# Trunk layer with norms, causal convolution, window pooling and gated feed-forward

A Trainium2 kernel in Tile, and a series of changes to it. Each change is traced through the code, then its result is given.

The kernel walks 2116 token columns in three blocks of 704, 704 and 708, with channels on the 128 partitions in `KC` = 8 chunks. Products with the weights run on TensorE in float32r, each fp32 operand split into a high and a low part, with `gemm` issuing three matmuls per 128-row chunk and column range into a two-bank tile from `ppool` (4 slots). VectorE and ScalarE do norms, convolutions, gates and the splits, mostly in tiles of one tag in `spool` (52 slots), while weights stream through `wpool` by DMA. Most work is written as Python generators; `drip` and `force` use the time model in `Pace`, and `flush` runs pending posts to their end, which sets the order in which the generators emit instructions inside `tc.manual_schedule()`. Tile adds the semaphores, and `room` holds an unforced generator back until the `spool` tiles that Python still references, with those asked for, number at most `S_SLOTS - RESERVE`.

## The inputs

The reference program's inputs, by name, type and shape:

~~~text
x_prompt: float32 [1, 2048, 1024]
x_sample: float32 [8, 8, 1024]
state_conv: float32 [1, 8, 30, 1024]
state_pool: float32 [1, 8, 15, 1024]
state_ffn: float32 [1, 8, 2, 5632]
meta_tokens: float32 [16, 1024]
norm1_g: float32 [1, 1024]
w_in: float32 [1, 1024, 5120]
conv_dw: float32 [1, 31, 1024]
conv_b: float32 [1, 1024]
ln_g: float32 [1, 1024]
ln_b: float32 [1, 1024]
w_conv_out: float32 [1, 1024, 1024]
w_pool: float32 [1, 4, 256, 256]
pool_scale: float32 [1, 1024]
w_out: float32 [1, 1024, 1024]
norm2_g: float32 [1, 1024]
w_up: float32 [1, 1024, 5632]
ffn_dw: float32 [1, 3, 5632]
w_down: float32 [1, 2816, 1024]
final_g: float32 [1024]
~~~

## The kernel

This version passes the check below. Parts that the changes do not touch are left out, as marked.

~~~python
import sys
from contextlib import ExitStack
import concourse.bass as bass
import concourse.tile as tile
from concourse import mybir
from concourse._compat import with_exitstack
F32 = mybir.dt.float32
F32R = mybir.dt.float32r
I32 = mybir.dt.int32
AF = mybir.ActivationFunctionType
ALU = mybir.AluOpType
P = 128
D = 1024
KC = D // P
F = 2816
FC = F // P
CW = 31
HC = CW - 1
WINS = (2, 4, 8, 16)
HP = 15
NS = 8
TS = 8
NSAMP = NS * TS
N_META = 16
SEQ = 2048
NP_ALL = N_META + SEQ
EPS = 1e-6
MAGIC = float(0x5F3759DF)
NBLK = 3
SBLK = 2
SKIP = 12
TOT = NP_ALL + NSAMP - SKIP
_W = TOT // NBLK // 4 * 4
WIDTHS = [_W + 4 * (i >= NBLK - (TOT - NBLK * _W) // 4) for i in range(NBLK)]
assert sum(WIDTHS) == TOT and all(w % 4 == 0 for w in WIDTHS)
COL0 = [sum(WIDTHS[:i]) for i in range(NBLK)]
NPB = [w - (NSAMP if i == SBLK else 0) for i, w in enumerate(WIDTHS)]
WMAX = max(WIDTHS)
O_N1, O_N2, O_FG, O_CB, O_LG, O_LB, O_PS, O_DW = 0, 8, 16, 24, 32, 40, 48, 56
O_FD = O_DW + KC * CW
O_IC = O_FD + 2 * FC * 3
O_ID = O_IC + 4 * 16
NCST = O_ID + P
S_SLOTS = 52
S_COLS = max(HC + WMAX, WMAX + 2)
W_BUFS = 4
RAW_BUFS = 2
PLAIN = 3
MIX_GROUPS = (6, 6, 3, 3, 4)
MIX_ROOM = 4
F_GROUPS = (6, 5, 5, 6)
LEAD = 4
SURE = 2
LATE = 130.0
AHEAD = 4
RESERVE = 3
SLACK = 200.0
CALM = 2500.0
JOIN = 3
TURN = 1
OWN = 4
POOL_ORDER = (1, 0, 3, 2)
MIXED = (NBLK - 1,)
BOTH, FIRST, SECOND = (0, 1), (0,), (1,)
SPLIT = (FIRST, SECOND)
class Pace:
    def __init__(self):
        self.free = dict(pe=0.0, dve=0.0, act=0.0, pool=0.0, dma=0.0)
        self.log = {}
        self.ring = {}
    @staticmethod
    def span(ap):
        return ap.offset, ap.offset + 1 + sum((n - 1) * s for s, n in ap.ap[1:])
    def over(self, ap):
        lo, hi = self.span(ap)
        return [v for (a, b), v in self.log.get(ap.tensor.name, {}).items() if a < hi and lo < b]
    def ready(self, ap, eng=None):
        return max((v[0][0] + (LATE if v[0][1] != eng else 0.0) for v in self.over(ap)), default=0.0)
    def put(self, eng, cost, outs, ins, late=0.0):
        t = self.free[eng]
        for ap in ins:
# ... lines 82 to 97 left out
class Unit:
    def __init__(self, w, mm, post, needs, wait):
        self.w, self.mm, self.post, self.needs, self.wait = w, mm, post, needs, wait
        self.joined = self.mixed = False
class Weight:
    def __init__(self, key, src, n):
        self.key, self.src, self.n = key, src, n
        self.raw = self.both = None
        self.known = self.again = False
class Task:
    def __init__(self, name, gen):
        self.name, self.gen, self.done, self.cond, self.start, self.after = name, gen, False, None, 0, ()
@with_exitstack
def trunk(ctx: ExitStack, tc: tile.TileContext, A, O):
    nc = tc.nc
    cpool = ctx.enter_context(tc.tile_pool(name="cpool", bufs=1))
    spool = ctx.enter_context(tc.tile_pool(name="spool", bufs=S_SLOTS))
    wpool = ctx.enter_context(tc.tile_pool(name="wpool", bufs=W_BUFS))
    mpool = ctx.enter_context(tc.tile_pool(name="mpool", bufs=2))
    dpool = ctx.enter_context(tc.tile_pool(name="dpool", bufs=1, space=bass.MemoryType.DRAM))
    ppool = ctx.enter_context(tc.tile_pool(name="ppool", bufs=4, space=bass.MemoryType.PSUM))
    pace = Pace()
    uid = [0]
    def nm(s):
        uid[0] += 1
        return f"{s}_{uid[0]}"
    def S(cols, dt=F32, what="s"):
        assert cols <= S_COLS
        t = spool.tile([P, cols], dt, tag="s", name=nm(what))
        held.append(t)
        return t
    held = []
    def room(k):
        def ok():
            held[:] = [t for t in held if sys.getrefcount(t) > 3]
            return len(held) + k <= S_SLOTS - RESERVE
        if not ok():
            yield "room", ok
    def PSUM():
        return pace.alloc("ps", 4, ppool.tile([P, 2, 512], F32, tag="ps", name=nm("ps")))
    def size(ap):
        n = 1
        for d in ap.shape[1:]:
            n *= d
        return n
    def dve(out, fixed, rate=0.96):
        return max(size(out) / rate + fixed, 195.0)
    def tt(out, a, b, op):
        nc.vector.tensor_tensor(out=out, in0=a, in1=b, op=op)
        pace.put("dve", dve(out, 68 + 60 * (b.space == bass.MemoryType.PSUM)), [out], [a, b])
    def stt(out, a, s, b, op0, op1):
        nc.vector.scalar_tensor_tensor(out=out, in0=a, scalar=s, in1=b, op0=op0, op1=op1)
        pace.put("dve", dve(out, 68 if isinstance(s, float) else 129), [out], [a, b])
    def ts(out, a, s1, s2, op0, op1=None):
        if op1 is None:
            nc.vector.tensor_scalar(out=out, in0=a, scalar1=s1, scalar2=None, op0=op0)
        else:
            nc.vector.tensor_scalar(out=out, in0=a, scalar1=s1, scalar2=s2, op0=op0, op1=op1)
        pace.put("dve", dve(out, 130, 1.92), [out], [a])
    def act(out, a, func, **kw):
        nc.scalar.activation(out, a, func, **kw)
        ptr = sum(not isinstance(v, float) for v in kw.values())
        pace.put("act", size(out) / 1.2 + 93 + 93 * ptr + 51 * (a.space == bass.MemoryType.PSUM), [out], [a])
    def pcopy(out, a):
        nc.gpsimd.tensor_copy(out, a)
        pace.put("pool", 220.0, [out], [a])
    def load(out, src):
        nc.sync.dma_start(out=out, in_=src)
        pace.put("dma", size(out) * P * 4 / 340.0, [out], [], late=2000.0)
    def load_later(out, src):
        nc.gpsimd.dma_start(out=out, in_=src)
        move = size(out) * P * 4 / 340.0
        pace.put("pool", 600.0, [out], [], late=2000.0 + move)
        pace.free["dma"] += move
    def store(dst, src, last=False):
        (nc.sync if last else nc.gpsimd).dma_start(out=dst, in_=src)
        move = size(src) * P * 4 / 340.0
        pace.put("pool", 600.0, [], [src], late=2000.0 + move)
        pace.free["dma"] += move
    def mm(out, lhsT, rhs, start, stop, rate=1.0, again=False):
        nc.tensor.matmul(out, lhsT=lhsT, rhs=rhs, start=start, stop=stop, skip_group_check=again)
        pace.put("pe", size(out) * rate / 2.4 + (15.5 if rate == 1.0 else 2.5), [out], [lhsT, rhs])
    cst = cpool.tile([P, NCST], F32, tag="cst", name="cst")
    half = cpool.tile([P, O_FD - O_LG], F32, tag="half", name="half")
    ones = cpool.tile([P, P], F32, tag="ones", name="ones")
    ones_r = ones.bitcast(F32R)
    ahist = cpool.tile([P, KC, HC], F32, tag="ahist", name="ahist")
    phist = cpool.tile([P, KC, HP], F32, tag="phist", name="phist")
    hhist = [cpool.tile([P, KC, 2], F32R, tag=f"hhist{i}", name=f"hhist{i}") for i in range(2)]
    uhist = cpool.tile([P, 2 * FC, 2], F32, tag="uhist", name="uhist")
    def col(o):
        return cst[:, o : o + 1]
    def hcol(o):
        return half[:, o - O_LG : o - O_LG + 1]
    def lead(b):
        return SKIP if b == 0 else 0
    def hw(b):
        return WIDTHS[b] // 2
    def hx(b):
        return (WIDTHS[b] + lead(b)) // 2
    def cols(b, ts_):
        return ts_[0] * hw(b), (ts_[-1] + 1) * hw(b)
    def sb(ap, b, ts_):
        c0, c1 = cols(b, ts_)
        return ap[:, c0:c1].rearrange("p (a c) -> p a c", a=len(ts_))
    def ps_of(ps, b, ts_, off=0):
        return ps[:, : len(ts_), off : off + hw(b)]
    def sx(ap, b, ts_):
        return ap[:, ts_[0] * hx(b) : (ts_[-1] + 1) * hx(b)].rearrange("p (a c) -> p a c", a=len(ts_))
    def px_of(ps, b, ts_):
        return ps[:, : len(ts_), : hx(b)]
    R = {}
# ... lines 210 to 213 left out
    wstate = {"load": 0, "split": 0, "done": 0, "raws": 0, "first": 0}
    def known(key):
        if key[0] != "dn":
            return kept.get(key)
        _, c, f0, f1 = key
        done = kept.get(("dn", c), (None, ()))
        return done[0][:, :, f0 * P : f1 * P] if all(f in done[1] for f in range(f0, f1)) else None
    def keep(key, n):
        if key[0] == "dn":
            _, c, f0, f1 = key
            if ("dn", c) not in kept:
                kept["dn", c] = dpool.tile([P, 2, F], F32, tag=f"keep_{len(kept)}", name=f"keep_{len(kept)}"), set()
            kept["dn", c][1].update(range(f0, f1))
            return known(key)
        kept[key] = dpool.tile([P, 2, n], F32, tag=f"keep_{len(kept)}", name=f"keep_{len(kept)}")
        return kept[key]
    def w_stores(upto):
        while stores and stores[0] <= upto:
            q = wq[stores.pop(0)]
            store(keep(q.key, q.n), q.both.bitcast(F32))
    def w_loads():
        while wstate["load"] < min(len(wq), wstate["first"] + LEAD):
            q = wq[wstate["load"]]
            q.known = known(q.key) is not None
            if q.known and wstate["load"] >= wstate["first"] + LEAD - 1:
                break
            if not q.known and wstate["raws"] >= wstate["done"] + RAW_BUFS:
                break
            w_stores(wstate["load"] - W_BUFS)
            q.both = pace.alloc("wb", W_BUFS, wpool.tile([P, 2, q.n], F32R, tag="wb", name=nm("wb")))
            if q.known:
                load(q.both.bitcast(F32), known(q.key))
            else:
                q.raw = pace.alloc("raw", RAW_BUFS, wpool.tile([P, q.n], F32, tag="raw", name=nm("raw"), bufs=RAW_BUFS))
                load(q.raw, q.src)
                wstate["raws"] += 1
            wstate["load"] += 1
    def w_split(i):
        q = wq[i]
        while q.raw is None and not q.known:
            yield "cond", lambda: q.raw is not None or q.known
        if q.known:
            return
        hi, lo = q.both[:, 0, :], q.both[:, 1, :]
# ... lines 258 to 266 left out
        w_stores(i - 1)
    def w_start(first):
        wstate["first"] = first
        w_loads()
        while wstate["split"] < min(len(wq), first + LEAD):
            j = wstate["split"]
            wsplits[j] = Task(("w", j), w_split(j))
            wstate["split"] += 1
    def w_ahead(i, first):
        w_start(first)
        split_upto(min(i + SURE, first + LEAD - 1))
    def split_upto(i):
        for j in sorted(wsplits):
            if j <= i:
                t = wsplits.pop(j)
                while not t.done:
                    step(t, True)
    def gemm(ps, w, pairs, rng, woff=0):
        wh, wl = w.both[:, 0, :], w.both[:, 1, :]
        last = len(pairs) - 1
        for k, (xh, xl) in enumerate(pairs):
            w0 = woff + k * P
            for i, (c0, c1) in enumerate(rng):
                o = ps[:, i, : c1 - c0]
                rh, rl = (x[i] if isinstance(x, tuple) else x[:, c0:c1] for x in (xh, xl))
                mm(o, wl[:, w0 : w0 + P], rh, k == 0, False)
                mm(o, wh[:, w0 : w0 + P], rl, False, False)
                mm(o, wh[:, w0 : w0 + P], rh, False, k == last)
            yield
    def rng(b, ts_, halo=0, rows="own"):
        h = hx(b) if rows == "all" else hw(b)
        o = lead(b) if rows == "h" else 0
        return [(o + t * h, o + (t + 1) * h + halo) for t in ts_]
    def at(ap, late=0.0):
        return "at", pace.ready(ap) + late
    def rsums(acc, n):
        ps = PSUM()
        k = 1 if n <= 512 else 2
        for t in range(k):
            mm(ps[:, t, : n // k], ones, acc[:, t * (n // k) : (t + 1) * (n // k)], True, True, 4.0)
        return ps[:, :k, : n // k]
    def rstd_ps(src, n, late=0.0):
        acc = yield from sumsq(src, n)
        yield at(acc, late)
        halves = 1 if n <= 512 else 2
        h = n // halves
        cuts = [(t, c) for t in range(halves) for c in [*range(0, h - P + 1, P)] + [h - P] * (h % P > 0)]
        k = len(cuts)
        ps = PSUM()
        for j, (t, c) in enumerate(cuts):
            mm(ps[:, 0, j : j + 1], acc[:, t * h + c : t * h + c + P], ones[:, :1], True, True, 260.0)
        del acc
        yield at(ps, late)
        w = mpool.tile([P, 4, 6], F32, tag="rs", name=nm("rs"), bufs=3)
        v, r, m, q = (w[:, i, :k] for i in range(4))
        ts(v, ps[:, 0, :k], EPS, None, ALU.add)
        ts(r.bitcast(I32), v.bitcast(I32), -0.5, MAGIC, ALU.mult, ALU.add)
        tt(m, r, r, ALU.mult)
        stt(m, m, -1.0, v, ALU.mult, ALU.mult)
        ts(q, m, 0.375, 1.25, ALU.mult, ALU.add)
        tt(q, q, m, ALU.mult)
        stt(r, q, 1.875, r, ALU.add, ALU.mult)
        tt(m, r, r, ALU.mult)
        stt(m, m, -0.5, v, ALU.mult, ALU.mult)
        stt(r, m, 1.5, r, ALU.add, ALU.mult)
        if late:
            yield at(r, late)
        for j, (t, c) in enumerate(cuts):
            mm(ps[:, t, c : c + P], w[:, 1, j : j + 1].to_broadcast([P, P]), cst[:, O_ID : O_ID + P], True, True, 4.0)
        yield at(ps)
        return ps[:, :halves, :h]
    def mean_of(x, n):
        yield from room(2)
        hi, lo = S(n, F32R), S(n, F32R)
        act(hi, x, AF.Copy)
        yield at(hi)
        tt(lo, x, hi.bitcast(F32), ALU.subtract)
        yield at(lo, CALM)
        ps = PSUM()
        k = 1 if n <= 512 else 2
        for t in range(k):
            c = slice(t * (n // k), (t + 1) * (n // k))
            mm(ps[:, t, : n // k], ones_r, lo[:, c], True, False)
            mm(ps[:, t, : n // k], ones_r, hi[:, c], False, True)
        return ps[:, :k, : n // k]
    def rstd_wide(src, n):
        acc = yield from sumsq(src, n)
        yield at(acc)
        ps = yield from mean_of(acc, n)
        del acc
        yield at(ps)
        yield from room(4)
        v, m, r = S(n), S(n), S(n)
        ts(wide(v, ps), ps, EPS, None, ALU.add)
        ts(r.bitcast(I32), v.bitcast(I32), -0.5, MAGIC, ALU.mult, ALU.add)
        act(m, r, AF.Square)
        yield at(m)
        stt(m, m, -1.0, v, ALU.mult, ALU.mult)
        q = S(n)
        ts(q, m, 0.375, 1.25, ALU.mult, ALU.add)
        yield
        tt(q, q, m, ALU.mult)
        stt(r, q, 1.875, r, ALU.add, ALU.mult)
        act(m, r, AF.Square)
        yield at(m)
        stt(m, m, -0.5, v, ALU.mult, ALU.mult)
        stt(r, m, 1.5, r, ALU.add, ALU.mult)
        yield at(r)
        return r
    def rstd_of(src, n, late=0.0):
        ps = yield from rstd_ps(src, n, late)
        yield from room(1)
        out = S(n)
        act(wide(out, ps), ps, AF.Copy)
        yield at(out)
        return out
    def wide(x, ps):
        return x.rearrange("p (a c) -> p a c", a=ps.shape[1])
    def sumsq(src, n):
        acc, prev = None, None
        for c in range(KC + 1):
            q = None
            if c < KC:
                s = yield from src(c)
                yield from room(1)
                q = S(n)
                act(q, s, AF.Square)
                del s
            if prev is not None:
                yield at(prev)
                if acc is None:
                    acc = prev
                else:
                    tt(acc, acc, prev, ALU.add)
            prev = q
        return acc
    def x_load(b, c, c0=0, c1=None):
        c1 = WIDTHS[b] if c1 is None else c1
        x = S(c1 - c0)
        load(x, A["x"][c, :, SKIP + COL0[b] + c0 : SKIP + COL0[b] + c1])
        return x
    def staggered(first):
        prev = None
        for c in range(KC + 1):
            cur = None
            if c < KC:
                cur = first(c)
                if not isinstance(cur, tuple):
                    cur = yield from cur
            if prev:
                x, hi, lo = prev
                yield at(hi)
                tt(lo, x, hi.bitcast(F32), ALU.subtract)
                del x, hi, lo
            prev = cur
            yield
    def norm1_first(ts_):
        c0, c1 = ts_[0] * hx(0), (ts_[-1] + 1) * hx(0)
        xs = [x_load(0, c, c0 - SKIP, c1 - SKIP) for c in range(KC)]
        yield at(xs[0])
        def src(c):
            yield
            return xs[c]
        r = yield from rstd_of(src, c1 - c0)
        if ts_[0] == 0:
            R["h", 0] = [(S(2 * hx(0), F32R), S(2 * hx(0), F32R)) for _ in range(KC)]
        def first(c):
            stt(xs[c], xs[c], col(O_N1 + c), r, ALU.mult, ALU.mult)
            act(R["h", 0][c][0][:, c0:c1], xs[c], AF.Copy)
            return xs[c], *(x[:, c0:c1] for x in R["h", 0][c])
        yield from staggered(first)
    def norm1_rstd(b):
        W = WIDTHS[b]
        yield from room(3)
        xs = [x_load(b, c) for c in range(2)]
        def src(c):
            x = xs.pop(0)
            if c + 2 < KC:
                xs.append(x_load(b, c + 2))
            yield at(x)
            return x
        R["rstd1", b] = yield from rstd_wide(src, W)
    def h_make(b, last):
        while ("rstd1", b) not in R:
            yield "cond", lambda: ("rstd1", b) in R
        W, r = WIDTHS[b], R["rstd1", b]
        xs = []
        h = []
        R["h", b] = h
        def first(c):
            while len(xs) + c < min(c + AHEAD, KC):
                yield from room(1)
                xs.append(x_load(b, len(xs) + c))
            x = xs.pop(0)
            yield at(x)
            stt(x, x, col(O_N1 + c), r, ALU.mult, ALU.mult)
            yield from room(2)
            hi, lo = S(W, F32R), S(W, F32R)
            act(hi, x, AF.Copy)
            h.append((hi, lo))
            return x, hi, lo
        yield from staggered(first)
        if last:
            del R["rstd1", b]
    def past(b, key, c, rows, src, bufs):
        if NPB[b] == WIDTHS[b]:
            return None
        def pre():
            t = mpool.tile([P, NS, rows + TS], F32, tag=key, name=nm(key), bufs=bufs)
            load(t, A[src][c])
            R[key, c] = t
        return pre
    def gate_post(b, c, ts_, ps):
        if ts_[0] == 0:
            R["t", b, c] = S(2 * hx(b))
        act(sx(R["t", b, c], b, ts_), px_of(ps, b, ts_), AF.Tanh, scale=0.5)
        yield
# ... lines 484 to 506 left out
    def sample_conv(c):
# ... lines 508 to 511 left out
        o = mpool.tile([P, NS, TS], F32, tag="sc", name=nm("sc"), bufs=KC)
        k = CW - 1
        act(o, s[:, :, k : k + TS], AF.Identity, scale=col(O_DW + c * CW + k), bias=col(O_CB + c))
        odd = mpool.tile([P, NS, TS], F32, tag="sc2", name=nm("sc2"), bufs=1)
# ... lines 516 to 524 left out
    def conv_pair(b, c):
# ... lines 526 to 542 left out
        for k in range(CW - 1):
            for cc, a, cv in both:
                stt(cv[:, :n], a[:, k : k + n], hcol(O_DW + cc * CW + k), cv[:, :n], ALU.mult, ALU.add)
                yield
    def conv_norm(b):
        W = WIDTHS[b]
        def sums(c):
            if c % 2 == 0:
                yield from conv_pair(b, c)
            yield
            return R["cv", b, c]
        acc = None
        for c in range(KC):
            cv = yield from sums(c)
            if c == 1:
                yield from room(1)
                acc = S(W)
                tt(acc, R["cv", b, 0], cv, ALU.add)
            elif c:
                tt(acc, acc, cv, ALU.add)
        yield at(acc)
        ps = (yield from mean_of(acc, W)) if b else rsums(acc, W)
        del acc
        yield at(ps)
        yield from room(1)
        mu = S(W)
        act(mu.rearrange("p (a c) -> p a c", a=2), ps, AF.Copy)
        def src(c):
            if c == 0:
                yield at(mu)
            cv = R["cv", b, c]
            tt(cv, cv, mu, ALU.subtract)
            yield
            return cv
        r = yield from (rstd_wide if b else rstd_ps)(src, W)
        for c in range(KC):
            cv = R["cv", b, c]
            cv = wide(cv, r) if len(r.shape) == 3 else cv
            tt(cv, cv, r, ALU.mult)
            R["cvn", b] = c + 1
            yield
    def silu(b):
        W = WIDTHS[b]
        R["s", b] = []
        stage = {}
        for c in range(KC + 2):
            if c < KC:
                ok = lambda: R.get(("cvn", b), 0) > c
                while not ok():
                    yield "cond", ok
                yield from room(3)
                cv = R.pop(("cv", b, c))
                t = S(W)
                act(t, cv, AF.Tanh, scale=hcol(O_LG + c), bias=hcol(O_LB + c))
                act(cv, cv, AF.Identity, scale=hcol(O_LG + c), bias=hcol(O_LB + c))
                stage[c] = (cv, t)
                del cv, t
            if 0 < c <= KC:
                cv, t = stage.pop(c - 1)
                yield at(cv)
                stt(t, t, 1.0, cv, ALU.add, ALU.mult)
                hi, lo = S(W, F32R), S(W, F32R)
                act(hi, t, AF.Copy)
                stage[c - 1] = (t, hi, lo)
                del cv, t, hi, lo
            if c > 1:
                t, hi, lo = stage.pop(c - 2)
                yield at(hi)
                tt(lo, t, hi.bitcast(F32), ALU.subtract)
                R["s", b].append((hi, lo))
                del t, hi, lo
            yield
    def pool_post(b, c, ps):
# ... lines 616 to 630 left out
        def window(u):
            cur, step, L = u, 1, u.shape[-1]
            while step < WINS[g]:
                if len(u.shape) == 2:
                    nxt = S(L)
                else:
                    nxt = mpool.tile(list(u.shape), F32, tag="pu2", name=nm("uw"), bufs=2)
# ... lines 638 to 649 left out
        if b == 0:
            e = mpool.tile([P, 16], F32, tag="e", name=nm("e"), bufs=2)
# ... lines 652 to 659 left out
    def wp_post(b, c, ps):
        q = S(WIDTHS[b])
        act(sb(q, b, BOTH), ps_of(ps, b, BOTH), AF.Copy, scale=hcol(O_PS + c))
        R["pb", b, c] = q
        yield
    def gb_post(b, c, ps):
        t = S(WIDTHS[b])
        act(sb(t, b, BOTH), ps_of(ps, b, BOTH), AF.Tanh, scale=0.5)
        yield at(t)
        q = R["pb", b, c]
        stt(q, t, 1.0, q, ALU.add, ALU.mult)
    def ga_post(b, c, ps):
        t = S(WIDTHS[b])
        act(sb(t, b, BOTH), ps_of(ps, b, BOTH), AF.Tanh, scale=0.5)
        R["ta", b, c] = t
        yield
    def co_post(b, c, ps):
        W = WIDTHS[b]
# ... lines 678 to 685 left out
    def spill(b, c):
        if ("xd", b, c) not in R:
            R["xd", b, c] = dpool.tile([P, WIDTHS[b]], F32, tag=f"xd_{b}_{c}", name=f"xd_{b}_{c}")
        store(R["xd", b, c], R.pop(("x1", b, c)))
    def fetch(b, c):
        x = R["x1", b, c] = S(WIDTHS[b])
        load(x, R["xd", b, c])
    def x_again(b, c):
        for k in range(0 if c == 0 else c + 2, min(c + 3, KC)):
            R["x1", b, k] = x_load(b, k)
    def add_post(b, c, ts_, ps, key):
        x = R["x1", b, c]
        yield at(x)
        tt(sb(x, b, ts_), sb(x, b, ts_), ps_of(ps, b, ts_), ALU.add)
        if key:
            for t in ts_:
                R.setdefault((key, b, t), set()).add(c)
        yield
    def order_of(ts_):
        return [*range(KC - 1, KC - 1 - TURN, -1), *range(KC - TURN)] if ts_ == SECOND else list(range(KC))
    def x_part(b, ts_, key):
        c0, c1 = cols(b, ts_)
        def src(k):
            c = order_of(ts_)[k]
            ok = lambda: all(c in R.get((key, b, t), ()) for t in ts_)
            while not ok():
                yield "cond", ok
            x = R["x1", b, c][:, c0:c1]
            yield at(x)
            return x
        return src
    def norm2(b, ts_):
        W, n = WIDTHS[b], NPB[b]
        c0, c1 = cols(b, ts_)
        r = yield from (rstd_wide if ts_ == BOTH else rstd_of)(x_part(b, ts_, "x1n"), c1 - c0)
        if ts_[0] == 0:
            R["h2", b] = []
        def first_mixed(c):
            h, t = hw(b), ts_[0]
            yield from room(4)
            if t == 0:
                x = S(2 * h + 2)
                tt(x[:, :2], hhist[0][:, c, :].bitcast(F32), hhist[1][:, c, :].bitcast(F32), ALU.add)
                R.setdefault(("xt", b), []).append(x)
                R["h2", b].append([])
            x = R["xt", b][c][:, 2 + c0 : 2 + c1]
            stt(x, R["x1", b, c][:, c0:c1], col(O_N2 + c), r, ALU.mult, ALU.mult)
            both = S(2 * h + 4, F32R)
            two = both[:, : h + 2], both[:, h + 2 :], both
            for i in range(2):
                pcopy(two[i][:, :2], R["h2", b][c][0][i][:, h:] if t else hhist[i][:, c, :])
            R["h2", b][c].append(two)
            act(two[0][:, 2:], x, AF.Copy)
            if t:
                spill(b, c)
            return x, two[0][:, 2:], two[1][:, 2:]
        def first(c):
            if b in MIXED:
                return (yield from first_mixed(c))
            yield from room(3)
            t = S(c1 - c0)
            stt(t, R["x1", b, c][:, c0:c1], col(O_N2 + c), r, ALU.mult, ALU.mult)
            if ts_[0] == 0:
                pair = S(W + 2, F32R), S(W + 2, F32R)
                for i in range(2):
                    pcopy(pair[i][:, :2], hhist[i][:, c, :])
                R["h2", b].append(pair)
            hi, lo = (x[:, 2 + c0 : 2 + c1] for x in R["h2", b][c])
            act(hi, t, AF.Copy)
            return t, hi, lo
        yield from staggered(first)
        if ts_[-1] == 1 and b + 1 < NBLK:
            for c in range(KC):
                for i in range(2):
                    pcopy(hhist[i][:, c, :], R["h2", b][c][i][:, n : n + 2])
    def halves(x, b):
        h = hw(b)
        return x[:, : h + 2], x[:, h : 2 * h + 2]
    def mixed_rows(b):
        n = hw(b) + 2
        ready = lambda: all(tasks["h2", b, ts_].done for ts_ in parts[b])
        while not ready():
            yield "cond", ready
        ops = R["mx", b] = {k: [] for k in (1, 2, 3, 4)}
        for k in range(KC // 2):
            yield from room(8)
            x0, x1 = R["xt", b][k], R["xt", b][k + KC // 2]
            b11, b12 = halves(x0, b)
            b21, b22 = halves(x1, b)
            ta, tb = S(2 * n), S(2 * n)
            t1, t2, t3, t4 = ta[:, :n], ta[:, n:], tb[:, :n], tb[:, n:]
            tt(t1, b12, b11, ALU.subtract)
            tt(t2, b22, t1, ALU.subtract)
            tt(t3, b22, b12, ALU.subtract)
            tt(t4, b21, t2, ALU.subtract)
            yield at(ta)
            for t, (i, j) in ((ta, (1, 2)), (tb, (3, 4))):
                hi, lo = S(2 * n, F32R), S(2 * n, F32R)
                act(hi, t, AF.Copy)
                yield at(hi)
                tt(lo, t, hi.bitcast(F32), ALU.subtract)
                ops[i].append((hi[:, :n], lo[:, :n], hi, lo))
                ops[j].append((hi[:, n:], lo[:, n:]))
                yield
        del R["xt", b]
    def mixed_weights():
# ... lines 792 to 795 left out
        for f in range(PLAIN, FC):
            yield from room(MIX_ROOM)
            v, g = (pace.alloc("raw", RAW_BUFS, wpool.tile([P, 2 * h], F32, tag="raw", name=nm("raw"), bufs=RAW_BUFS)) for _ in range(2))
# ... lines 799 to 851 left out
    def v_post(b, f, ts_, ps):
        if ts_[0] == 0:
            R["v", b, f] = S(WIDTHS[b])
        yield from up_conv(b, f, ts_, ps, R["v", b, f])
    def g_post(b, f, ts_, ps):
        yield from g_conv(b, f, ts_, ps)
        yield from fg_post(b, f, ts_)
# ... lines 859 to 877 left out
    def pair(b, f):
# ... lines 879 to 883 left out
        def mmf(_):
# ... lines 885 to 894 left out
            pq = S(2 * n)
            def prod(o, i, c, xs, start):
                split_upto(w[i])
                wt = wq[w[i]].both
# ... lines 899 to 903 left out
            def copy(dst, src):
                def gen():
                    yield at(src)
                    act(dst, src, AF.Copy)
                t = Task("post", gen())
                posts.insert(0, t)
                return t
            def done(t):
                while not t.done:
                    step(t, True)
            x, a, bb, d = ps1[:, 0, :n], ps1[:, 1, :n], ps2[:, 0, :n], ps2[:, 1, :n]
            def ready(k):
                while box["n"] < k:
                    yield "cond", lambda: box["n"] >= k
            def sums():
                u = pu[:, n:]
                yield from ready(4)
# ... lines 921 to 968 left out
            if pres[1]:
                pres[1]()
            prod(a, 2, h, b22, False)
            w_start(w[3])
            box["n"] = 6
            yield
            prod(bb, 3, 0, mx[4], False)
            w_start(w[3] + 1)
            box["n"] = 7
            if f == FC - 1:
                del R["h2", b], R["mx", b]
            yield
        units.append(Unit(w[0], mmf, None, (("mx", b),), False))
        units[-1].mixed = True
    def final(b, ts_):
        c0, c1 = cols(b, ts_)
        last = b == NBLK - 1 and ts_[-1] == 1
        if b == NBLK - 1:
            r = yield from (rstd_ps if last else rstd_of)(x_part(b, ts_, "x2n"), c1 - c0)
        else:
            r = yield from rstd_wide(x_part(b, ts_, "x2n"), c1 - c0)
        for c in range(KC):
            x = R["x1", b, c][:, c0:c1]
            o = wide(x, r) if len(r.shape) == 3 else x
            calm = lambda: b == NBLK - 1 or pace.free["dma"] < pace.free["pe"]
            yield "room", calm
            stt(o, o, col(O_FG + c), r, ALU.mult, ALU.mult)
            store(O["y"][c, :, COL0[b] + c0 : COL0[b] + c1], x, b == NBLK - 1)
            if ts_[-1] == 1:
                del R["x1", b, c]
            yield
    def histories():
        yield from room(1)
        o = S(KC * HC).rearrange("p (a c) -> p a c", a=KC)
        act(o, ahist, AF.Copy, scale=0.5)
        store(O["conv_p"], o)
        store(O["pool_p"], phist)
        del o
        ok = lambda: R.get("uhist") == 2 * FC
        while not ok():
            yield "cond", ok
# ... lines 1010 to 1015 left out
    def W(key, src, n=None):
        wq.append(Weight(key, src, n or src.shape[1]))
        return len(wq) - 1
    def join(first):
        for u in units[first + 1 :]:
            u.joined = True
    def add_task(name, gen, start=0, after=()):
        tasks[name] = t = Task(name, gen)
        t.start, t.after = start, after
        order.append(t)
    def std_unit(w, pairs, b, ts_, post, needs=(), wait=False, halo=0, pre=None, drop=None, hold=None, rows="own"):
        box = []
        def mmf(w):
# ... lines 1029 to 1035 left out
        def after():
            ps = box.pop()
            yield at(ps)
            yield from post(ps)
        units.append(Unit(w, mmf, None if hold is not None and ts_ == FIRST else after, needs, wait))
    def gate(b, c, w, nd, ts_=BOTH):
        std_unit(w, lambda: R["h", b], b, ts_, lambda ps: gate_post(b, c, ts_, ps), nd, rows="all")
    def value(b, c, w, nd, ts_=BOTH, drop=False):
        std_unit(
            w, lambda: R["h", b], b, ts_, lambda ps: value_post(b, c, ts_, ps), nd,
            pre=past(b, "sa", c, HC, "st_conv", 3), drop=("h", b) if drop else None, rows="all",
        )
    def w_gate(c):
        return W(("in", KC + c), A["w_in"][KC + c])
    def w_value(c):
        return W(("in", c), A["w_in"][c])
# ... lines 1052 to 1085 left out
    def in_unit(b, part, c, post, nd, pre=None, drop=None):
        std_unit(
            W(("in", part * KC + c), A["w_in"][part * KC + c]), lambda: R["h", b], b, BOTH, lambda ps: post(b, c, ps), nd, pre=pre, drop=drop,
            rows="all" if part == 2 else "h",
        )
    def PG(b, nd, ga):
        def zp(c):
            in_unit(b, 2, c, pool_post, nd, past(b, "su", c, HP, "st_pool", 3))
# ... lines 1094 to 1102 left out
            def post():
                for d in range(2):
                    yield from wp_post(b, 2 * g + d, box.pop(0))
# ... lines 1106 to 1138 left out
    def WO(b, parts):
        mark["WO", b] = len(units)
        ws = {}
        for ts_ in parts:
            for c in order_of(ts_):
                if ts_ != SECOND or c < KC - TURN:
                    ws[c] = W(("out", c), A["w_out"][c])
                std_unit(
                    ws[c], lambda: R["m", b], b, ts_,
                    lambda ps, c=c, ts_=ts_: add_post(b, c, ts_, ps, "x1n"), (), wait=c == order_of(ts_)[0],
                    pre=(lambda c=c: x_again(b, c)) if ts_ == parts[0] else None,
                    drop=("m", b) if ts_ == parts[-1] and c == order_of(ts_)[-1] else None,
                )
                if c == 1 and ts_ == FIRST:
                    join(mark["WO", b])
    def up(b, m, w, nd, ts_=BOTH, hold=None):
        f = m % FC
        def rows():
# ... lines 1157 to 1168 left out
    def w_up(m):
        return W(("up", m), A["w_up"][m])
    def DN(b, f0, f1, parts=(BOTH,)):
        first = len(units)
        ws = {}
# ... lines 1174 to 1221 left out
    for b in range(NBLK):
        if b:
            PG(b, (("h1b", b),), False)
        C(b, (("h1b", b),), b > 0)
        WO(b, parts.get(b, (BOTH,)))
        if 0 < b < NBLK - 1:
            mark["G", b + 1] = len(units)
            G(b + 1, (("h1", b + 1),))
        FF(b, parts.get(b, (BOTH,)), SPLIT if b == NBLK - 1 else (BOTH,))
    add_task(("h1", 0, FIRST), norm1_first(FIRST))
    add_task(("h1", 0, SECOND), norm1_first(SECOND))
    for b in range(NBLK):
        if b + 1 < NBLK:
            add_task(("r1", b + 1), norm1_rstd(b + 1), mark["WO", b] if b else 2)
            add_task(("h1", b + 1), h_make(b + 1, False), mark["WO", b] if b else 0, [("r1", b + 1)])
        if b == 0:
            add_task(("cv", 0), conv_norm(0))
        add_task(("s", b), silu(b), mark["mid", b] if b else mark["C", 0] - 2, [("cv", b)])
        for ts_ in parts.get(b, (BOTH,)):
            add_task(("h2", b, ts_), norm2(b, ts_))
        if b in MIXED:
            add_task(("mx", b), mixed_rows(b), after=[("h2", b, parts[b][-1]), ("mw",)])
        for ts_ in SPLIT[::-1] if b == NBLK - 1 else (BOTH,):
            add_task(("y", b, ts_), final(b, ts_), mark["PG", b + 1] + 6 if b + 1 < NBLK else 0)
        if b + 1 < NBLK:
            add_task(("h1b", b + 1), h_make(b + 1, True), mark["up_end", b], [("r1", b + 1)])
        if b + 1 < NBLK:
            if b + 1 == SBLK:
                for c in range(KC):
                    add_task(("sc", c), sample_conv(c))
            add_task(("cv", b + 1), conv_norm(b + 1), after=[("sc", c) for c in range(KC)] if b + 1 == SBLK else ())
    add_task(("hist",), histories(), mark["WO", NBLK - 1])
    add_task(("mw",), mixed_weights(), mark["PG", 1] + 6)
    now = {"i": 0}
    def step(t, force=False):
        if not force and t.cond is not None and t.cond[0] != "at" and not t.cond[1]():
            return False
        t.cond = None
        try:
            y = next(t.gen)
        except StopIteration:
            t.done = True
            return True
        t.cond = y
        if force and y is not None and y[0] == "cond" and not y[1]():
            raise RuntimeError(f"{t.name} can't be forced")
        return True
    posts = []
    def wait(t):
        return t.cond[1] if t.cond is not None and t.cond[0] == "at" else 0.0
# ... lines 1272 to 1280 left out
    def force(name):
        t = tasks[name]
        for other in t.after:
            force(other)
        free = pace.free
        while not t.done:
            if wait(t) <= free["dve"]:
                step(t, True)
                continue
            live = [o for o in under_way() if o is not t]
            if any(wait(o) <= free["dve"] and step(o) for o in live):
                continue
            o = min([t] + [o for o in live if free["dve"] < wait(o)], key=wait)
            free["dve"] = wait(o)
            step(o, o is t)
    def flush(keep):
        while len(posts) > keep:
            t = posts.pop(0)
            while not t.done:
                step(t, True)
    def drip():
        free = pace.free
        while free["dve"] < free["pe"] - SLACK:
# ... lines 1304 to 1306 left out
            live = [t for t in live if not t.done]
            if any(wait(t) <= free["dve"] and step(t) for t in live):
                continue
            soon = [t for t in live if free["dve"] < wait(t) < free["pe"] - SLACK]
# ... lines 1311 to 1315 left out
    with tc.manual_schedule():
# ... lines 1317 to 1327 left out
        for i, q in reversed(list(enumerate(wq))):
            parts_ = [("dn", q.key[1], f) for f in range(*q.key[2:])] if q.key[0] == "dn" else [q.key]
            q.again = all(k in last for k in parts_)
            last.update((k, i) for k in parts_)
        oldest = [u.w for u in units]
        for i in reversed(range(len(units) - 1)):
            oldest[i] = min(oldest[i], oldest[i + 1])
        i = 0
        while i < len(units):
            now["i"] = i
            e = i + 1
            while e < len(units) and units[e].joined:
                e += 1
            group = units[i:e]
            needs = [name for u in group for name in u.needs]
            flush(0 if group[0].wait or any(not tasks[name].done for name in needs if name[0] != "mx") else 1)
            if i == 0:
                force(needs[0])
                act(half, cst[:, O_LG:O_FD], AF.Copy, scale=0.5)
            w_ahead(max(u.w for u in group), oldest[i])
            for name in needs:
                force(name)
            turns = [u.mm(wq[u.w]) for u in group]
            while turns:
                turns = [t for t in turns if next(t, turns) is not turns]
                if len(group) > 1 or group[0].mixed:
                    drip()
            for u in group:
                if u.post:
                    posts.append(Task("post", u.post()))
            if e < len(units):
                w_start(oldest[e])
                split_upto(units[e].w + 1)
            drip()
            i = e
        flush(0)
        for t in order:
            force(t.name)
_OUTS = {
    "y": (KC, P, TOT),
# ... lines 1368 to 1374 left out
def kernel(**inputs):
# ... lines 1376 to 1378 left out
    I = {k: np.asarray(v) for k, v in inputs.items()}
    def cols(v):
        return v.reshape(-1, P).T
    def wtiles(w):
        k, n = w.shape
        return np.ascontiguousarray(w.reshape(k // P, P, n // P, P).transpose(2, 1, 0, 3)).reshape(n // P, P, k)
    def state(s, new):
        b, r, c = s.shape
        out = np.zeros((c // P, P, b, r + new), s.dtype)
        out[:, :, :, :r] = s.transpose(2, 0, 1).reshape(c // P, P, b, r)
        return out
# ... lines 1390 to 1422 left out
    A = {k: nc.dram_tensor(f"in_{k}", v.shape, mybir.dt.from_np(v.dtype), kind="ExternalInput").ap() for k, v in arrays.items()}
    O = {k: nc.dram_tensor(f"out_{k}", s, F32, kind="ExternalOutput").ap() for k, s in _OUTS.items()}
# ... lines 1425 to 1432 left out
    def tail_p(t):
        p, c, r_ = t.shape
        return np.ascontiguousarray(t.transpose(2, 1, 0)).reshape(1, 1, r_, c * p)
    def tail_s(t, rows):
        c, p, b, r_ = t.shape
        return np.ascontiguousarray(t[:, :, :, r_ - rows :].transpose(2, 3, 0, 1)).reshape(1, b, rows, c * p)
# ... lines 1439 to 1444 left out
~~~

## The check

Each version is built for the chip and then run in the instruction-level simulator with its race detector on. The run must end, and the outputs must be finite and agree with the reference within bounds. A version can fail by a data race (a PSUM bank conflict among them), a semaphore race, a deadlock, NaN or inf, wrong values, a read of memory that it has not written, or a refusal by the build. The simulator fills memory that was never written with NaN and refuses most reads of bytes that still belong to an earlier tile. Tile gives a tile its slot at its first write; tiles of one tag take their slots in the order in which the code first writes them, while other ready work may be reordered; a deadlock over slots is found when the kernel is built.

## Change 1, to the kernel above

~~~diff
--- before.py
+++ after.py
@@ -56,6 +56,7 @@
 RESERVE = 3
 SLACK = 200.0
 CALM = 2500.0
+SUMS = 4
 JOIN = 3
 TURN = 1
 OWN = 4
@@ -305,17 +306,24 @@
         for t in range(k):
             mm(ps[:, t, : n // k], ones, acc[:, t * (n // k) : (t + 1) * (n // k)], True, True, 4.0)
         return ps[:, :k, : n // k]
-    def rstd_ps(src, n, late=0.0):
-        acc = yield from sumsq(src, n)
-        yield at(acc, late)
+    def rstd_ps(src, n, late=0.0, accs=None):
+        if accs is None:
+            accs = [(yield from sumsq(src, n))]
+        yield at(accs[0], late)
         halves = 1 if n <= 512 else 2
         h = n // halves
         cuts = [(t, c) for t in range(halves) for c in [*range(0, h - P + 1, P)] + [h - P] * (h % P > 0)]
         k = len(cuts)
         ps = PSUM()
-        for j, (t, c) in enumerate(cuts):
-            mm(ps[:, 0, j : j + 1], acc[:, t * h + c : t * h + c + P], ones[:, :1], True, True, 260.0)
-        del acc
+        for i, acc in enumerate(accs):
+            if i:
+                yield at(acc)
+            for j, (t, c) in enumerate(cuts):
+                a = acc[:, t * h + c : t * h + c + P]
+                mm(ps[:, 0, j : j + 1], a, ones[:, :1], i == 0, i == len(accs) - 1, 260.0, again=len(accs) > 1)
+        del acc, a
+        accs.clear()
+        mark["sums"] = mark.get("sums", 0) + 1
         yield at(ps, late)
         w = mpool.tile([P, 4, 6], F32, tag="rs", name=nm("rs"), bufs=3)
         v, r, m, q = (w[:, i, :k] for i in range(4))
@@ -373,8 +381,8 @@
         stt(r, m, 1.5, r, ALU.add, ALU.mult)
         yield at(r)
         return r
-    def rstd_of(src, n, late=0.0):
-        ps = yield from rstd_ps(src, n, late)
+    def rstd_of(src, n, late=0.0, accs=None):
+        ps = yield from rstd_ps(src, n, late, accs)
         yield from room(1)
         out = S(n)
         act(wide(out, ps), ps, AF.Copy)
@@ -382,7 +390,7 @@
         return out
     def wide(x, ps):
         return x.rearrange("p (a c) -> p a c", a=ps.shape[1])
-    def sumsq(src, n):
+    def sumsq(src, n, apart=False):
         acc, prev = None, None
         for c in range(KC + 1):
             q = None
@@ -396,10 +404,12 @@
                 yield at(prev)
                 if acc is None:
                     acc = prev
-                else:
+                elif c < KC or not apart:
                     tt(acc, acc, prev, ALU.add)
+            if c == KC - 1:
+                last = q
             prev = q
-        return acc
+        return [acc, last] if apart else acc
     def x_load(b, c, c0=0, c1=None):
         c1 = WIDTHS[b] if c1 is None else c1
         x = S(c1 - c0)
@@ -422,17 +432,34 @@
             yield
     def norm1_first(ts_):
         c0, c1 = ts_[0] * hx(0), (ts_[-1] + 1) * hx(0)
-        xs = [x_load(0, c, c0 - SKIP, c1 - SKIP) for c in range(KC)]
+        xs = R["x0", ts_] = [x_load(0, c, c0 - SKIP, c1 - SKIP) for c in range(KC)]
         yield at(xs[0])
         def src(c):
             yield
             return xs[c]
-        r = yield from rstd_of(src, c1 - c0)
+        if ts_ == FIRST:
+            accs = yield from sumsq(src, c1 - c0, True)
+        else:
+            ok = lambda: len(R.get(("q", 0), ())) == KC
+            while not ok():
+                yield "cond", ok
+            qs = R.pop(("q", 0))
+            accs = [qs.pop(0) for _ in range(SUMS)]
+            while qs:
+                tt(accs[len(qs) % SUMS], accs[len(qs) % SUMS], qs.pop(0), ALU.add)
+            del qs, R["x0", FIRST], R["x0", SECOND]
+            yield "room", lambda: now["i"] > 0
+        r = yield from (rstd_ps if ts_ == FIRST else rstd_of)(src, c1 - c0, accs=accs)
         if ts_[0] == 0:
             R["h", 0] = [(S(2 * hx(0), F32R), S(2 * hx(0), F32R)) for _ in range(KC)]
         def first(c):
-            stt(xs[c], xs[c], col(O_N1 + c), r, ALU.mult, ALU.mult)
+            x = wide(xs[c], r) if ts_ == FIRST else xs[c]
+            stt(x, x, col(O_N1 + c), r, ALU.mult, ALU.mult)
             act(R["h", 0][c][0][:, c0:c1], xs[c], AF.Copy)
+            if ts_ == FIRST:
+                q = S(hx(0))
+                act(q, R["x0", SECOND][c], AF.Square)
+                R.setdefault(("q", 0), []).append(q)
             return xs[c], *(x[:, c0:c1] for x in R["h", 0][c])
         yield from staggered(first)
     def norm1_rstd(b):
@@ -983,8 +1010,11 @@
     def final(b, ts_):
         c0, c1 = cols(b, ts_)
         last = b == NBLK - 1 and ts_[-1] == 1
-        if b == NBLK - 1:
-            r = yield from (rstd_ps if last else rstd_of)(x_part(b, ts_, "x2n"), c1 - c0)
+        if last:
+            accs = yield from sumsq(x_part(b, ts_, "x2n"), c1 - c0, True)
+            r = yield from rstd_ps(None, c1 - c0, accs=accs)
+        elif b == NBLK - 1:
+            r = yield from rstd_of(x_part(b, ts_, "x2n"), c1 - c0)
         else:
             r = yield from rstd_wide(x_part(b, ts_, "x2n"), c1 - c0)
         for c in range(KC):
@@ -1344,7 +1374,12 @@
             if i == 0:
                 force(needs[0])
                 act(half, cst[:, O_LG:O_FD], AF.Copy, scale=0.5)
-            w_ahead(max(u.w for u in group), oldest[i])
+                w_start(oldest[0])
+                split_upto(2)
+                while not tasks["h1", 0, SECOND].cond or tasks["h1", 0, SECOND].cond[0] != "room":
+                    step(tasks["h1", 0, SECOND], True)
+            else:
+                w_ahead(max(u.w for u in group), oldest[i])
             for name in needs:
                 force(name)
             turns = [u.mm(wq[u.w]) for u in group]
@@ -1355,6 +1390,10 @@
             for u in group:
                 if u.post:
                     posts.append(Task("post", u.post()))
+            if i == 0:
+                now["i"] = e
+                while mark["sums"] < 2:
+                    step(tasks["h1", 0, SECOND], True)
             if e < len(units):
                 w_start(oldest[e])
                 split_upto(units[e].w + 1)
~~~

The change sums squares in several accumulators that `rstd_ps` adds in PSUM, accumulator by accumulator, and has the `FIRST` task of `norm1_first` square the `SECOND` half's tiles. Two things are to be checked: whether each column of `ps[:, 0, :k]` keeps its `accs[0]` sum through the other columns' matmuls until later `accs` are added, and whether `R["x0", SECOND]` is set before `FIRST` reads it.

`ps` has shape `[P, 2, 512]` in fp32, so `ps[:, 0, :]` is one 2 KiB bank. For n = 358 (`norm1_first`) or 354 (the last `final`), `cuts` has three entries, so three columns of that bank are written on all 128 partitions. At i = 0, three matmuls with start set go to columns 0, 1 and 2.

The Trainium skill's page "PSUM — Partial Sum Buffer" states that such a matmul clears the written bits, not the data, of the whole bank in every quadrant it writes. Column 1's start clears column 0's bit, and column 2's start clears column 1's. At i = 1, columns 0 and 1 therefore overwrite and lose `accs[0]`; only column 2 adds. With `apart`, `accs[0]` holds seven of the eight squares; with `SUMS = 4` it holds two.

`R["x0", SECOND]` is assigned before that generator's first yield. `step(tasks["h1", 0, SECOND], True)` runs it to that yield ahead of the unit loop, well before FIRST reaches `first`, so this place holds. In the last `final`, columns 0 to 225 of the half are scaled by a far too large `r` and stored to `O["y"]`.

Verdict: it gives wrong values.

Result: the version gave wrong values.

~~~text
output 0 (1, 2048, 1024): relative error 6.522e-01 (under 2e-2 is asked for); farthest at (0, 1795, 401): 36.54121017456055 for 11.081283569335938
output 1 (8, 8, 1024): relative error 1.130e-06 (under 2e-2 is asked for); farthest at (7, 4, 111): -4.581662654876709 for -4.581676959991455
output 2 (1, 1, 30, 1024): relative error 4.731e-07 (under 2e-2 is asked for); farthest at (0, 0, 13, 368): -1.4660042524337769 for -1.4660067558288574
output 3 (1, 1, 15, 1024): relative error 4.390e-07 (under 2e-2 is asked for); farthest at (0, 0, 0, 755): 2.6528069972991943 for 2.6528096199035645
output 4 (1, 1, 2, 5632): relative error 1.016e-06 (under 2e-2 is asked for); farthest at (0, 0, 1, 5540): -2.751279830932617 for -2.751267194747925
[cut]
~~~

## Change 2, to the kernel above

~~~diff
--- before.py
+++ after.py
@@ -56,6 +56,7 @@
 RESERVE = 3
 SLACK = 200.0
 CALM = 2500.0
+SUMS = 2
 JOIN = 3
 TURN = 1
 OWN = 4
@@ -305,17 +306,22 @@
         for t in range(k):
             mm(ps[:, t, : n // k], ones, acc[:, t * (n // k) : (t + 1) * (n // k)], True, True, 4.0)
         return ps[:, :k, : n // k]
-    def rstd_ps(src, n, late=0.0):
-        acc = yield from sumsq(src, n)
-        yield at(acc, late)
+    def rstd_ps(src, n, late=0.0, accs=None):
+        if accs is None:
+            accs = [(yield from sumsq(src, n))]
         halves = 1 if n <= 512 else 2
         h = n // halves
         cuts = [(t, c) for t in range(halves) for c in [*range(0, h - P + 1, P)] + [h - P] * (h % P > 0)]
         k = len(cuts)
         ps = PSUM()
+        yield at(accs[-1], late)
         for j, (t, c) in enumerate(cuts):
-            mm(ps[:, 0, j : j + 1], acc[:, t * h + c : t * h + c + P], ones[:, :1], True, True, 260.0)
-        del acc
+            for i, acc in enumerate(accs):
+                a = acc[:, t * h + c : t * h + c + P]
+                mm(ps[:, 0, j : j + 1], a, ones[:, :1], i == 0, i == len(accs) - 1, 260.0)
+        del acc, a
+        accs.clear()
+        mark["sums"] = mark.get("sums", 0) + 1
         yield at(ps, late)
         w = mpool.tile([P, 4, 6], F32, tag="rs", name=nm("rs"), bufs=3)
         v, r, m, q = (w[:, i, :k] for i in range(4))
@@ -373,8 +379,8 @@
         stt(r, m, 1.5, r, ALU.add, ALU.mult)
         yield at(r)
         return r
-    def rstd_of(src, n, late=0.0):
-        ps = yield from rstd_ps(src, n, late)
+    def rstd_of(src, n, late=0.0, accs=None):
+        ps = yield from rstd_ps(src, n, late, accs)
         yield from room(1)
         out = S(n)
         act(wide(out, ps), ps, AF.Copy)
@@ -422,17 +428,34 @@
             yield
     def norm1_first(ts_):
         c0, c1 = ts_[0] * hx(0), (ts_[-1] + 1) * hx(0)
-        xs = [x_load(0, c, c0 - SKIP, c1 - SKIP) for c in range(KC)]
+        xs = R["x0", ts_] = [x_load(0, c, c0 - SKIP, c1 - SKIP) for c in range(KC)]
         yield at(xs[0])
         def src(c):
             yield
             return xs[c]
-        r = yield from rstd_of(src, c1 - c0)
+        if ts_ == FIRST:
+            accs = None
+        else:
+            ok = lambda: len(R.get(("q", 0), ())) == KC
+            while not ok():
+                yield "cond", ok
+            qs = R.pop(("q", 0))
+            accs = [qs.pop(0) for _ in range(SUMS)]
+            while qs:
+                tt(accs[len(qs) % SUMS], accs[len(qs) % SUMS], qs.pop(0), ALU.add)
+            del qs, R["x0", FIRST], R["x0", SECOND]
+            yield "room", lambda: now["i"] > 0
+        r = yield from (rstd_ps if ts_ == FIRST else rstd_of)(src, c1 - c0, accs=accs)
         if ts_[0] == 0:
             R["h", 0] = [(S(2 * hx(0), F32R), S(2 * hx(0), F32R)) for _ in range(KC)]
         def first(c):
-            stt(xs[c], xs[c], col(O_N1 + c), r, ALU.mult, ALU.mult)
+            x = wide(xs[c], r) if ts_ == FIRST else xs[c]
+            stt(x, x, col(O_N1 + c), r, ALU.mult, ALU.mult)
             act(R["h", 0][c][0][:, c0:c1], xs[c], AF.Copy)
+            if ts_ == FIRST:
+                q = S(hx(0))
+                act(q, R["x0", SECOND][c], AF.Square)
+                R.setdefault(("q", 0), []).append(q)
             return xs[c], *(x[:, c0:c1] for x in R["h", 0][c])
         yield from staggered(first)
     def norm1_rstd(b):
@@ -1344,7 +1367,12 @@
             if i == 0:
                 force(needs[0])
                 act(half, cst[:, O_LG:O_FD], AF.Copy, scale=0.5)
-            w_ahead(max(u.w for u in group), oldest[i])
+                w_start(oldest[0])
+                split_upto(2)
+                while not tasks["h1", 0, SECOND].cond or tasks["h1", 0, SECOND].cond[0] != "room":
+                    step(tasks["h1", 0, SECOND], True)
+            else:
+                w_ahead(max(u.w for u in group), oldest[i])
             for name in needs:
                 force(name)
             turns = [u.mm(wq[u.w]) for u in group]
@@ -1355,6 +1383,10 @@
             for u in group:
                 if u.post:
                     posts.append(Task("post", u.post()))
+            if i == 0:
+                now["i"] = e
+                while mark["sums"] < 2:
+                    step(tasks["h1", 0, SECOND], True)
             if e < len(units):
                 w_start(oldest[e])
                 split_upto(units[e].w + 1)
~~~

The change lets `rstd_ps` add several accumulators in PSUM, column by column, and has the `FIRST` task of `norm1_first` square the `SECOND` half's tiles for two such sums. Two things are to be checked: whether each column's group in `ps[:, 0, :k]` is complete before the next column's `start`, and whether `R["x0", SECOND]` is set before `FIRST` reads it.

`for j, (t, c) in enumerate(cuts):` is the outer loop and `accs` the inner one, with no yield inside either. A column thus gets its start matmul and, where there are two accumulators, its adding matmul directly after it. The Trainium skill's page "PSUM — Partial Sum Buffer" states that matmuls complete in program order and that a start clears the bank's written bits but not its data. Column 1's start therefore finds column 0's sum finished, and that sum stays readable for `ts(v, ps[:, 0, :k], ...)`.

`R["x0", ts_]` is set before the generator's first yield. FIRST yields at `xs[0]`, a load with `late=2000.0`. `step(tasks["h1", 0, SECOND], True)` then runs SECOND to its own first yield, before the unit loop calls `force`. FIRST reads the list only in `first`, after its statistics.

FIRST appends eight squares, so SECOND's `ok` is true once FIRST is done, and its next stop is the "room" yield that the new loop looks for. The 16 `x` tiles, 16 `h` tiles and 8 squares make 40 of 52 slots. The `x0` lists are deleted only after all eight squares exist.

Verdict: it passes the check.

Result: the version passed the check.

## Change 3, on top of change 2

~~~diff
--- before.py
+++ after.py
@@ -307,18 +307,18 @@
             mm(ps[:, t, : n // k], ones, acc[:, t * (n // k) : (t + 1) * (n // k)], True, True, 4.0)
         return ps[:, :k, : n // k]
     def rstd_ps(src, n, late=0.0, accs=None):
-        if accs is None:
-            accs = [(yield from sumsq(src, n))]
+        accs = accs or [(yield from sumsq(src, n))]
+        yield at(accs[0], late)
         halves = 1 if n <= 512 else 2
         h = n // halves
         cuts = [(t, c) for t in range(halves) for c in [*range(0, h - P + 1, P)] + [h - P] * (h % P > 0)]
         k = len(cuts)
         ps = PSUM()
-        yield at(accs[-1], late)
-        for j, (t, c) in enumerate(cuts):
-            for i, acc in enumerate(accs):
+        for i, acc in enumerate(accs):
+            yield at(acc, late)
+            for j, (t, c) in enumerate(cuts):
                 a = acc[:, t * h + c : t * h + c + P]
-                mm(ps[:, 0, j : j + 1], a, ones[:, :1], i == 0, i == len(accs) - 1, 260.0)
+                mm(ps[:, 0, j : j + 1], a, ones[:, :1], i == 0, i == len(accs) - 1, 260.0, again=len(accs) > 1)
         del acc, a
         accs.clear()
         mark["sums"] = mark.get("sums", 0) + 1
~~~

The change swaps the loops in `rstd_ps`, so that all columns take one accumulator before the next, with a yield before each and `again` set for several. Two things are to be checked: whether each column of `ps[:, 0, :k]` keeps its `accs[0]` sum through the other columns' matmuls until `accs[1]` is added, and whether work let in by those yields leaves the bank of `ps` untouched.

`ps[:, 0, :k]` lies in one 2 KiB bank, since `ps` is `[P, 2, 512]` in fp32. The SECOND task passes two accumulators with n = 358, so `cuts` starts at 0, 128 and 230 and k = 3. At i = 0, the three columns each get a matmul with start set, on all 128 partitions.

The Trainium skill's page "PSUM — Partial Sum Buffer" states that a start clears the written bits of the whole bank in the quadrants written and leaves the data. After the third start, only column 2's bit is set. At i = 1, columns 0 and 1 find clear bits and overwrite, so `accs[0]`, four of the eight squares, is lost there; column 2 adds. `again` sets `skip_group_check`; `start` and `stop` are passed on as before.

Other work run at the yields takes other `ps` tiles. Four slots of two banks fill the eight banks without sharing, so the bank itself is left alone. The damage comes from the task's own starts: for the first 230 columns of block 0's second half `r` is too large, and `R["h", 0]` carries it into `O["y"]`.

Verdict: it gives wrong values.

Result: the version gave wrong values.

~~~text
output 0 (1, 2048, 1024): relative error 9.750e-02 (under 2e-2 is asked for); farthest at (0, 555, 496): -2.92826771736145 for 1.2044907808303833
output 1 (8, 8, 1024): relative error 1.129e-06 (under 2e-2 is asked for); farthest at (7, 4, 111): -4.581662654876709 for -4.581676959991455
output 2 (1, 1, 30, 1024): relative error 4.731e-07 (under 2e-2 is asked for); farthest at (0, 0, 13, 368): -1.4660042524337769 for -1.4660067558288574
output 3 (1, 1, 15, 1024): relative error 4.390e-07 (under 2e-2 is asked for); farthest at (0, 0, 0, 755): 2.6528069972991943 for 2.6528096199035645
output 4 (1, 1, 2, 5632): relative error 1.016e-06 (under 2e-2 is asked for); farthest at (0, 0, 1, 5540): -2.751279830932617 for -2.751267194747925
[cut]
~~~
